# A change to a kernel

A Trainium2 kernel in raw Bass. Each change is traced through the code before it is run; then its result is given, and at the end why.

## The inputs

From the reference program:

~~~python
D_MODEL = 1024
BATCH = 1
SEQ = 256
DEPTH = 2
MIX_A = 512
SGU_GROUPS = 4
SGU_DG = MIX_A // SGU_GROUPS
CHUNK = 128
N_Q_HEADS = 8
N_KV_HEADS = 2
HEAD_DIM = 64
GQ = N_Q_HEADS // N_KV_HEADS
MIX_B = N_Q_HEADS * HEAD_DIM
MIX_WIDTH = MIX_A + MIX_B
WINDOW = 128
BLOCK = 128
N_BUCKETS = 32
MAX_DISTANCE = 128
D_FF = 2816
IN_COLS = 2 * MIX_A + MIX_B + 2 * N_KV_HEADS * HEAD_DIM
EPS = 1e-6
NEG_INF = -1e30
kernel_name = "hybrid_sgu_swa_macaron_encoder"
_drawn_inputs = setup_inputs
def setup_inputs(seed: int = 0) -> dict:
    key = jax.random.key(seed)
    ks = jax.random.split(key, 20)
    f = jnp.float32
    nrm = lambda k, shape, scale: jax.random.normal(k, shape, f) * scale
    gain = lambda k, shape: 1.0 + 0.05 * jax.random.normal(k, shape, f)
    return {
        "x": jax.random.normal(ks[0], (BATCH, SEQ, D_MODEL), f),
        "ffn1_norm": gain(ks[1], (DEPTH, D_MODEL)),
        "ffn1_w_in": nrm(ks[2], (DEPTH, D_MODEL, 2 * D_FF), D_MODEL ** -0.5),
        "ffn1_w_out": nrm(ks[3], (DEPTH, D_FF, D_MODEL), D_FF ** -0.5),
        "mix_norm": gain(ks[4], (DEPTH, D_MODEL)),
        "w_mix_in": nrm(ks[5], (DEPTH, D_MODEL, IN_COLS), D_MODEL ** -0.5),
        "sgu_norm": gain(ks[6], (DEPTH, MIX_A)),
        "sgu_w": nrm(ks[7], (DEPTH, SGU_GROUPS, CHUNK, CHUNK), 0.5 * CHUNK ** -0.5),
        "sgu_b": gain(ks[8], (DEPTH, SGU_GROUPS, CHUNK)),
        "q_norm": gain(ks[9], (DEPTH, HEAD_DIM)),
        "k_norm": gain(ks[10], (DEPTH, HEAD_DIM)),
        "sink": nrm(ks[11], (DEPTH, N_Q_HEADS), 0.5),
        "rel_bias": nrm(ks[12], (N_BUCKETS, N_Q_HEADS), 0.5),
        "w_mix_out": nrm(ks[13], (DEPTH, MIX_WIDTH, D_MODEL), MIX_WIDTH ** -0.5),
        "ffn2_norm": gain(ks[14], (DEPTH, D_MODEL)),
        "ffn2_w_in": nrm(ks[15], (DEPTH, D_MODEL, 2 * D_FF), D_MODEL ** -0.5),
        "ffn2_w_out": nrm(ks[16], (DEPTH, D_FF, D_MODEL), D_FF ** -0.5),
    }
def setup_inputs(seed=0):
    import zlib
    import numpy as np
    out = dict(_drawn_inputs(seed))
    spreads = {}
    factors = {'sgu_norm': 3.929, 'q_norm': 8.0, 'k_norm': 8.0, 'sink': 8.0}
    for name, (base, spread) in spreads.items():
        noise = np.random.default_rng([zlib.crc32(name.encode()), seed]).standard_normal(out[name].shape)
        drawn = base * np.exp(spread * noise) if base else spread * noise
        out[name] = __import__('jax').numpy.asarray(drawn.astype(out[name].dtype))
    for name, factor in factors.items():
        out[name] = (out[name] * factor).astype(out[name].dtype)
    return out
~~~

## The kernel

This version passes the check below. Parts that the changes do not touch are left out, as marked.

~~~python
from contextlib import ExitStack
import numpy as np
import concourse.bass as bass
from concourse import mybir
F32 = mybir.dt.float32
F32R = mybir.dt.float32r
BF16 = mybir.dt.bfloat16
ACT = mybir.ActivationFunctionType
ALU = mybir.AluOpType
AX_X = mybir.AxisListType.X
P = 128
EPS = 1e-6
NEG_INF = -1e30
WINDOW = 128
N_BUCKETS = 32
MAX_DISTANCE = 128
SLOTS = 6
RAW = 3
UNIT = 2048
FC = 256
LAYER_POS = 78
EMPTY = 44
BIAS_AFTER = 4
LAYER_UNITS = LAYER_POS - 1
FFN_BASE = (0, 45)
POS_KV, POS_Q, POS_V, POS_U, POS_OUT = 33, 34, 36, 38, 40
OUT_TILES = (4, 6, 0, 2)
RAW_UNITS = tuple(len([p for p in range(LAYER_POS) if p % RAW == r and p != EMPTY]) for r in range(RAW))
def nth(p):
    return p if p < EMPTY else p - 1
def pos_in(f, c, u):
    return FFN_BASE[f] + (u if c == 0 else 3 * c - 1 + u)
def pos_out(f, c):
    return FFN_BASE[f] + (3 * c + 4 if c < 10 else 32)
def bucket_of(rel):
    nb = N_BUCKETS // 2
    n = np.abs(rel)
    exact = nb // 2
    large = exact + (np.log(np.maximum(n, 1).astype(np.float32) / exact)
                     / np.log(MAX_DISTANCE / exact) * (nb - exact)).astype(np.int32)
    return (rel > 0).astype(np.int32) * nb + np.where(n < exact, n, np.minimum(large, nb - 1))
def by_tokens(v):
    return v.rearrange("p k (i n) -> p k i n", n=32)
def by_channel(v):
    return v.rearrange("p (i k n) -> p k i n", i=4, n=32)
def h_as_loaded(v, kk):
    return v.rearrange("p (i t k n) -> p k t i n", i=4, t=2, k=2)[:, kk, :, :, :]
def h_as_tokens(v):
    return v.rearrange("p (t i n) -> p t i n", t=2, i=4)
def runs_of_buckets():
    rel = np.arange(-WINDOW, WINDOW + 1)
    b = bucket_of(rel)
    cuts = [0] + [i for i in range(1, len(b)) if b[i] != b[i - 1]] + [len(b)]
    return [(int(rel[a]), int(rel[z - 1]) + 1, int(b[a])) for a, z in zip(cuts, cuts[1:])]
FILLS = ["k0", "k1", "q0", "q1", "p0a", "p0b", "p1a", "p1b", "p2a", "p2b", "p3a", "p3b"]
ROW_HALVES = (slice(0, 64), slice(64, 128))
BY_ACT = [n for n in FILLS if not n.endswith("b")]
BY_DVE = [n for n in FILLS if n.endswith("b") or n[0] in "kq"]
PROJ = ["KV", "Q", "V", "U"]
TAKEN = ["KV0", "KV1", "Q0", "Q1", "V0", "V1", "U0", "U1"]
NORMED = ["K0", "K1", "Q0", "Q1", "V0", "V1"]
def encoder(nc, x, ffn1_norm, ffn1_w_in, ffn1_w_out, mix_norm, w_mix_in, sgu_norm, sgu_w, sgu_b,
            q_norm, k_norm, sink, rel_bias, w_mix_out, ffn2_norm, ffn2_w_in, ffn2_w_out, out):
    _, S, D = x.shape
    DEPTH = ffn1_w_in.shape[0]
    DFF = ffn1_w_out.shape[1]
    NCH = DFF // FC
    MIX_A = sgu_norm.shape[1]
    NG = sgu_w.shape[1]
    HD = q_norm.shape[1]
    NH = sink.shape[1]
    KT = D // P
# ... lines 73 to 76 left out
    mix_out = w_mix_out.rearrange("l (k p) n -> l p k n", p=P)
    x_tiles = x.rearrange("b (t p) d -> (b t) p d", p=P)
    out_tiles = out.rearrange("b (t p) d -> (b t) p d", p=P)
    RELS = 2 * S - 1
    COPIES = 16
    h_rows = nc.dram_tensor("h_rows", (P, 2 * FC), F32, kind="Internal").ap()
    a_rows = nc.dram_tensor("a_rows", (DEPTH, 2, P, MIX_A), F32, kind="Internal").ap()
    bias_rows = nc.dram_tensor("bias_rows", (NH, COPIES, RELS), F32, kind="Internal").ap()
    with ExitStack() as ctx:
        def sb(name, shape, dt=F32):
            return ctx.enter_context(nc.sbuf_tensor(name, shape, dt))
        def bank(name):
            return ctx.enter_context(nc.psum_tensor(name, [P, 512], F32))
        def sem(name):
            return ctx.enter_context(nc.semaphore(name))
# ... lines 92 to 97 left out
        hT_hi = sb("hT_hi", [P, 2, 2, S], F32R)
        hT_lo = sb("hT_lo", [P, 2, 2, S], F32R)
# ... lines 100 to 115 left out
        h_blocks, h_turns, h_cols = small[:, 2:4, :].rearrange("p t n -> p (t n)"), qs[:, 0, :], gv[:, 0, :]
# ... lines 117 to 122 left out
        NROW = 60
# ... lines 124 to 126 left out
        G_Q, G_K, G_B = 3 * KT, 3 * KT + 1, 3 * KT + 2
# ... lines 128 to 142 left out
        U = [bank("U0"), bank("U1")]
        TR = [bank("TR0"), bank("TR1")]
        GU = (U, TR)
        acc = [[bank("C0"), bank("C1")], [bank("D0"), bank("D1")]]
        C0, C1 = acc[0]
        PROJ_BANK = {"KV0": U[0], "KV1": U[1], "Q0": C0, "Q1": C1, "V0": U[0], "V1": U[1],
                     "U0": acc[1][0], "U1": U[0]}
        PV, SG = acc[1][1], U[1]
# ... lines 151 to 169 left out
        gu_ready = sem("gu_ready")
        silu_done = sem("silu_done")
        h_done = sem("h_done")
        h_turned = sem("h_turned")
        h_stored = sem("h_stored")
        h_loaded = sem("h_loaded")
        hT_psum = sem("hT_psum")
        hT_hi_done = sem("hT_hi_done")
        hT_lo_done = sem("hT_lo_done")
        acc_ready = sem("acc_ready")
        half_sum = sem("half_sum")
        quarter_sum = sem("quarter_sum")
        part_added = sem("part_added")
# ... lines 183 to 219 left out
        def n_unit(L, p, j=0):
            return L * LAYER_UNITS + j * 6 + (nth(p) + 1)
        def n_used(L, p, j=0):
            return L * LAYER_UNITS + j * 6 + (SLOTS + nth(p) + 1)
        def n_slot_free(L, p, j=0):
            if p < SLOTS:
                return L * LAYER_UNITS + (p + 1)
            return n_used(L, p - SLOTS if p - SLOTS != EMPTY else p - 2 * SLOTS, j)
        def n_raw_free(L, p, j=0):
            if p < RAW:
                return L * LAYER_UNITS + (p + 1)
            q = p - RAW if p - RAW != EMPTY else p - 2 * RAW
            return L * LAYER_UNITS + j * 6 + (RAW + nth(q) + 1)
        def n_loaded(L, p, j=0):
            k = p // RAW - (1 if p > EMPTY and p % RAW == EMPTY % RAW else 0)
            return L * (32 * RAW_UNITS[p % RAW]) + j * 64 + 32 * (k + 1)
        def n_ffn(L, f, c, t, j=0):
            return L * (4 * NCH) + j * 4 + (2 * NCH * f + 2 * c + t + 1)
        def n_gu(L, f, c, j=0):
            return L * (2 * NCH) + j * 2 + (NCH * f + c + 1)
        def n_turned(L, f, c, j=0):
            return L * (2 * (NCH - 1)) + j * 2 + ((NCH - 1) * f + c + 1)
        def n_hT(L, f, t):
            return L * 4 + (2 * f + t + 1)
        def n_tran(L, q, t, half):
            return L * 12 + (4 * q + 2 * t + half + 1)
        def n_x_new(L, ph, t, half):
            return L * 12 + (4 * (ph + 1) + 2 * t + half + 1)
        def n_inv(L, q, t):
            return L * 6 + (2 * q + t + 1)
        def n_of(L, names, name):
            return L * len(names) + (names.index(name) + 1)
        block = ctx.enter_context(nc.Block())
        @block.sync
        def _(sp):
            def load(L, p, parts, j=0):
                sp.wait_ge(lo_ready, n_raw_free(L, p, j))
                sp.sem_inc(turns_sp, 1)
                dst = raw[:, p % RAW, :]
                for d, s in parts(dst):
                    sp.dma_start(d, s).then_inc(unit_loaded[p % RAW], 16)
            def load_in(L, f, c, u, j=0):
                def parts(dst):
                    d = dst.rearrange("p (k g n) -> p k g n", k=4, g=2)
                    for g in range(2):
                        cols = bass.ds(j * (2 * FC) + (g * DFF + c * FC), FC)
                        yield d[:, :, g, :], w_in[f][bass.ds(L, 1), :, 4 * u:4 * u + 4, cols][0]
                load(L, pos_in(f, c, u), parts, j)
            def load_first(L, u, parts=(0, 1)):
                if 0 in parts:
                    sp.wait_ge(lo_ready, n_raw_free(L, u))
                    sp.sem_inc(turns_sp, 1)
                d = raw[:, u, :].rearrange("p (k g n) -> p k g n", k=4, g=2)
                for part in parts:
                    landed, ks = (first_loaded, unit_loaded)[part][u], slice(2 * part, 2 * part + 2)
                    for g in range(2):
                        sp.dma_start(d[:, ks, g, :], w_in[0][L, :, 4 * u + 2 * part:4 * u + 2 * part + 2,
                                                             g * DFF:g * DFF + FC]).then_inc(landed, 16)
            def load_out(L, f, c, j=0):
                def parts(dst):
                    for kk in range(2):
                        yield (dst[:, kk * D:(kk + 1) * D],
                               w_out[f][bass.ds(L, 1), :, bass.ds(j * 4 + (2 * c + kk), 1), :][0, :, 0, :])
                load(L, pos_out(f, c), parts, j)
            def load_mix(L, p, col, width, k0):
                def parts(dst):
                    n = UNIT // width // 2
                    d = dst.rearrange("p (k n) -> p k n", n=width)
                    for i in range(2):
                        yield (d[:, i * n:(i + 1) * n, :],
                               mix_in[bass.ds(L, 1), :, k0 + i * n:k0 + (i + 1) * n, col:col + width][0])
                load(L, p, parts)
            def load_mix_out(L, i):
                def parts(dst):
                    for kk in range(2):
                        yield dst[:, kk * D:(kk + 1) * D], mix_out[bass.ds(L, 1), :, OUT_TILES[i] + kk, :][0]
                load(L, POS_OUT + i, parts)
            def store_a(L, t):
                sp.wait_ge(a_turned, L * 2 + (t + 1))
                sp.dma_start(a_rows[L, t], qs[:, t, :]).then_inc(a_stored, 16)
            def load_a(L, t):
                sp.wait_ge(a_stored, L * 32 + 16 * (t + 1))
                for j in range(4):
                    src = bass.AP(a_rows.tensor, (2 * L + t) * P * MIX_A + j * P,
                                  [[MIX_A, 32], [32 * MIX_A, 4], [1, P]])
                    sp.dma_start(gv[32 * j:32 * j + 32, t, :].rearrange("p (i n) -> p i n", i=4), src
                                 ).then_inc(a_loaded[t], 16)
            def store_h(L, f, c, j=0):
                sp.wait_ge(h_turned, n_turned(L, f, c, j))
                sp.dma_start(h_rows, h_turns).then_inc(h_stored, 16)
            def load_h(L, f, c, j=0):
                sp.wait_ge(h_stored, 16 * n_turned(L, f, c, j))
                for g in range(4):
                    src = bass.AP(h_rows.tensor, g * P, [[2 * FC, 32], [32 * 2 * FC, 4], [1, P]])
                    sp.dma_start(h_cols[32 * g:32 * g + 32, :].rearrange("p (i n) -> p i n", i=4), src
                                 ).then_inc(h_loaded, 16)
            def ffn_weights(L, f, after):
                def chunk(c, j=0):
                    load_in(L, f, c + 1, 0, j)
                    load_in(L, f, c + 1, 1, j)
                    store_h(L, f, c - 1, j)
                    load_h(L, f, c - 1, j)
                    load_out(L, f, c, j)
                load_in(L, f, 1, 0)
                load_in(L, f, 1, 1)
                load_out(L, f, 0)
                with sp.Fori(0, 4) as j:
                    chunk(1, j)
                    chunk(2, j)
                chunk(9)
                load_out(L, f, 10)
                if after is not None:
                    after()
                store_h(L, f, 9)
                load_h(L, f, 9)
            sp.dma_start(xs[:, 0, :], x_tiles[0]).then_inc(x_loaded[0], 16)
            load_first(0, 0)
            load_first(0, 1, (0,))
            sp.dma_start(xs[:, 1, :], x_tiles[1]).then_inc(x_loaded[1], 16)
            load_first(0, 1, (1,))
            for L in range(DEPTH):
                ffn_weights(L, 0, lambda: load_mix(L, POS_KV, 3 * MIX_A, 4 * HD, 0))
                for i, (p, col) in enumerate([(POS_Q, 2 * MIX_A), (POS_V, MIX_A), (POS_U, 0)]):
                    for u in range(2):
                        load_mix(L, p + u, col, MIX_A, 4 * u)
                for i in range(3):
                    load_mix_out(L, i)
                store_a(L, 0)
                load_mix_out(L, 3)
                load_a(L, 0)
                store_a(L, 1)
                load_in(L, 1, 0, 0)
                load_a(L, 1)
                load_in(L, 1, 0, 1)
                ffn_weights(L, 1, (lambda: load_first(L + 1, 0)) if L < DEPTH - 1 else None)
                if L < DEPTH - 1:
                    load_first(L + 1, 1)
            for t, half in ((0, 0), (0, 1), (1, 0)):
                sp.wait_ge(x_new, n_x_new(DEPTH - 1, 2, t, half))
                cols = slice(half * 512, (half + 1) * 512)
                sp.dma_start(out_tiles[t][:, cols], xs[:, t, cols]).then_inc(stored, 16)
            sp.wait_ge(x_new, n_x_new(DEPTH - 1, 2, 1, 1))
            sp.dma_start(out_tiles[1][:, 512:768], xs[:, 1, 512:768]).then_inc(stored, 16)
            sp.wait_ge(stored, 80)
        @block.gpsimd
        def _(pool):
            steps = 0
            def step(ins):
                nonlocal steps
                steps += 1
                ins.then_inc(pool_step, 1)
                pool.wait_ge(pool_step, steps)
# ... lines 372 to 375 left out
            pool.memset(mhalf[:, :], -0.5).then_inc(consts_ready, 1)
            def rsqrt(L, dst, src, tmp, n, width):
                pool.sem_inc(turns_pool, 1)
                step(pool.tensor_scalar(tmp, src, 1.0 / n, EPS, ALU.mult, ALU.add))
                return pool.tensor_tensor(dst, tmp, mhalf[:, 0:width], ALU.pow)
            def inverse_rms(L, q, t):
                pool.wait_ge(ms_done, n_inv(L, q, t))
                rsqrt(L, inv[:, t:t + 1], ms[:, t:t + 1], mean[:, 30 + t:31 + t], D, 1).then_inc(inv_done, 1)
            def norm(L, name, c0, groups, n):
                pool.wait_ge(sums_done, n_of(L, NORMED, name))
                rsqrt(L, rstd[:, c0:c0 + groups], sums[:, c0:c0 + groups], mean[:, c0:c0 + groups], n,
                      groups).then_inc(rstd_done, 1)
# ... lines 388 to 431 left out
        def _(act):
            def split(L, p, j=0):
                act.wait_ge(unit_loaded[p % RAW], n_loaded(L, p, j))
                act.wait_ge(units_used, n_slot_free(L, p, j))
                act.activation(w_hi[:, p % SLOTS, :], raw[:, p % RAW, :], ACT.Copy).then_inc(hi_ready, 1)
            def split_first(L, p):
                act.wait_ge(first_loaded[p], 32 * (L + 1))
                act.wait_ge(units_used, n_slot_free(L, p))
                act.activation(w_hi[:, p, 0:UNIT // 2], raw[:, p, 0:UNIT // 2], ACT.Copy).then_inc(half_hi, 1)
            def split_rest(L, p):
                act.wait_ge(unit_loaded[p], n_loaded(L, p))
                act.activation(w_hi[:, p, UNIT // 2:], raw[:, p, UNIT // 2:], ACT.Copy).then_inc(hi_ready, 1)
            def silu(L, f, c, t, j=0):
                if t == 0:
                    act.wait_ge(gu_ready, n_gu(L, f, c, j))
                else:
                    act.wait_ge(units_used, n_used(L, pos_in(f, c, 1), j))
                if c == 0:
                    act.wait_ge(inv_done, n_inv(L, 2 * f, t))
                act.activation(gate[:, t, :], GU[c % 2][t][:, 0:FC], ACT.Silu, scale=inv[:, t:t + 1]).then_inc(silu_done, 1)
            def take_hT(L, f, t):
                act.wait_ge(hT_psum, n_hT(L, f, t))
                act.activation(hT_hi[:, 0, :, t * P:(t + 1) * P],
                               TR[t][:, 0:FC].rearrange("p (k n) -> p k n", k=2), ACT.Copy).then_inc(hT_hi_done, 1)
            def round_h(L, f, c, j=0):
                act.wait_ge(h_loaded, 64 * n_turned(L, f, c, j))
                for kk in range(2):
                    act.activation(h_as_tokens(hT_hi[:, c % 2, kk, :]), h_as_loaded(h_cols, kk), ACT.Copy
                                   ).then_inc(hT_hi_done, 1)
            def sum_squares(L, ph, t):
                if ph < 0:
                    act.wait_ge(x_loaded[t], 16)
                else:
                    act.wait_ge(x_new, n_x_new(L, ph, t, 1))
                if ph >= 0 or t == 1:
                    act.wait_ge(ms_done, n_inv(L, ph + 1, t) - 1)
                act.activation(sq[:, :].bitcast(BF16), xs[:, t, :], ACT.Square, accum_out=ms[:, t:t + 1]).then_inc(ms_done, 1)
            def take_xT(L, q, t, halves=(0, 1)):
                for half in halves:
                    act.wait_ge(xg_done, n_tran(L, q, t, half))
                    act.activation(xT_hi[:, 4 * half:4 * half + 4, t * P:(t + 1) * P],
                                   xg[:, half, :].rearrange("p (k n) -> p k n", k=4), ACT.Copy).then_inc(xT_hi_done, 1)
            def ffn(L, f, after):
                def chunk(c, j=0):
                    split(L, pos_in(f, c + 1, 0), j)
                    round_h(L, f, c - 1, j)
                    split(L, pos_in(f, c + 1, 1), j)
                    silu(L, f, c, 0, j)
                    silu(L, f, c, 1, j)
                    split(L, pos_out(f, c), j)
                split(L, pos_in(f, 1, 0))
                silu(L, f, 0, 0)
                if L == 0 and f == 0:
                    sum_squares(0, -1, 1)
                    silu(L, f, 0, 1)
                    split(L, pos_in(f, 1, 1))
                else:
                    split(L, pos_in(f, 1, 1))
                    silu(L, f, 0, 1)
                split(L, pos_out(f, 0))
                chunk(1)
                with act.Fori(0, 4) as j:
                    chunk(2, j)
                    chunk(3, j)
                split(L, pos_out(f, 10))
                round_h(L, f, 9)
                silu(L, f, 10, 0)
                if after is not None:
                    split(L, after[0])
                elif L < DEPTH - 1:
                    split_first(L + 1, 0)
                    split_rest(L + 1, 0)
                take_hT(L, f, 0)
                if after is not None:
                    split(L, after[1])
                elif L < DEPTH - 1:
                    split_first(L + 1, 1)
                    split_rest(L + 1, 1)
                silu(L, f, 10, 1)
                take_hT(L, f, 1)
                if after is None and L == DEPTH - 1:
                    act.wait_ge(x_new, n_x_new(L, 2, 1, 1) + 1)
                    act.dma_start(out_tiles[1][:, 768:1024], xs[:, 1, 768:1024]).then_inc(stored, 16)
                    return
                sum_squares(L, 2 * f, 0)
                if after is None:
                    if L < DEPTH - 1:
                        take_xT(L, 3, 0)
                else:
                    take_xT(L, 1, 0)
                    split(L, after[2])
                sum_squares(L, 2 * f, 1)
# ... lines 524 to 533 left out
            def take_squares(L, name, n):
                t = int(name[-1])
                if name == "K0":
                    act.wait_ge(ms_done, n_inv(L, 1, 1))
                else:
                    act.wait_ge(sums_done, n_of(L, NORMED, NORMED[NORMED.index(name) - 1]))
                act.activation(sq[:, 0:n], PROJ_BANK[name.replace("K", "KV")][:, 0:n], ACT.Square,
                               scale=inv[:, t:t + 1]).then_inc(sq_done, 1)
            def squares_v(L, t):
                act.wait_ge(sums_done, n_of(L, NORMED, NORMED[NORMED.index(f"V{t}") - 1]))
                act.wait_ge(proj_taken, n_of(L, TAKEN, f"V{t}"))
                act.activation(sq[:, :], gv[:, t, :], ACT.Square).then_inc(sq_done, 1)
            def evacuate(L, name, dst, width=512, scale=1.0):
                n = FILLS.index(name)
                act.wait_ge(tr_filled, n_of(L, FILLS, name))
                src = TR[n % 2][:, 0:width]
                if len(dst.shape) == 3:
                    src = src.rearrange("p (k n) -> p k n", k=dst.shape[1])
                act.activation(dst, src, ACT.Copy, scale=scale).then_inc(tr_act, 1)
            def take_o(L, t):
                act.wait_ge(pv_ready, L * 4 + (2 * t + 2))
                act.activation(xT_hi[:, 4:8, t * P:(t + 1) * P], PV[:, :].rearrange("p (k n) -> p k n", k=4),
                               ACT.Copy).then_inc(o_hi_done, 1)
            def take_a(L, t):
                act.wait_ge(a_loaded[t], (L + 1) * 64)
                act.activation(by_tokens(xT_hi[:, 0:4, t * P:(t + 1) * P]), by_channel(gv[:, t, :]),
                               ACT.Copy).then_inc(a_hi_done, 1)
# ... lines 561 to 628 left out
        def _(dve):
            steps = 0
            def step(ins):
                nonlocal steps
                steps += 1
                ins.then_inc(dve_step, 1)
                dve.wait_ge(dve_step, steps)
            def split(L, p, j=0):
                dve.wait_ge(hi_ready, n_unit(L, p, j))
                dve.tensor_tensor(w_lo[:, p % SLOTS, :], raw[:, p % RAW, :], w_hi[:, p % SLOTS, :].bitcast(F32),
                                  ALU.subtract).then_inc(lo_ready, 1)
            def split_first(L, p):
                dve.wait_ge(half_hi, L * 2 + (p + 1))
                dve.tensor_tensor(w_lo[:, p, 0:UNIT // 2], raw[:, p, 0:UNIT // 2], w_hi[:, p, 0:UNIT // 2].bitcast(F32),
                                  ALU.subtract).then_inc(half_lo, 1)
            def split_rest(L, p):
                dve.wait_ge(hi_ready, n_unit(L, p))
                dve.tensor_tensor(w_lo[:, p, UNIT // 2:], raw[:, p, UNIT // 2:], w_hi[:, p, UNIT // 2:].bitcast(F32),
                                  ALU.subtract).then_inc(lo_ready, 1)
            def multiply(L, f, c, t, j=0):
                dve.wait_ge(silu_done, n_ffn(L, f, c, t, j))
                up, silu_ = GU[c % 2][t][:, FC:2 * FC], gate[:, t, :]
                if c == 10:
                    dve.scalar_tensor_tensor(out=h[:, t, :], in0=up, scalar=0.5, in1=silu_, op0=ALU.mult, op1=ALU.mult
                                             ).then_inc(h_done, 1)
                    return
                for kk in range(2):
                    to = h_blocks.rearrange("p (g t k n) -> p t k g n", g=4, t=2, k=2)[:, t, kk, :, :]
                    last = dve.scalar_tensor_tensor(out=to, in0=up[:, kk * P:(kk + 1) * P].rearrange("p (g n) -> p g n", g=4),
                                                    scalar=0.5,
                                                    in1=silu_[:, kk * P:(kk + 1) * P].rearrange("p (g n) -> p g n", g=4),
                                                    op0=ALU.mult, op1=ALU.mult)
                last.then_inc(h_done, 1)
            def turn_h(L, f, c, j=0):
                dve.wait_ge(h_done, n_ffn(L, f, c, 1, j))
                dve.transpose(h_turns, h_blocks).then_inc(h_turned, 1)
            def rest_h(L, f, c, j=0):
                for kk in range(2):
                    dve.wait_ge(hT_hi_done, n_ffn(L, f, c, kk, j))
                    dve.tensor_tensor(h_as_tokens(hT_lo[:, c % 2, kk, :]), h_as_loaded(h_cols, kk),
                                      h_as_tokens(hT_hi[:, c % 2, kk, :]).bitcast(F32), ALU.subtract).then_inc(hT_lo_done, 1)
            def take_hT(L, f, t):
                dve.wait_ge(hT_hi_done, n_ffn(L, f, 10, t))
                cols = slice(t * P, (t + 1) * P)
                dve.tensor_tensor(hT_lo[:, 0, :, cols], TR[t][:, 0:FC].rearrange("p (k n) -> p k n", k=2),
                                  hT_hi[:, 0, :, cols].bitcast(F32), ALU.subtract).then_inc(hT_lo_done, 1)
            def residual(L, ph, t):
                if t == 0:
# ... lines 677 to 679 left out
                else:
                    if ph == 2 and L == DEPTH - 1:
                        dve.wait_ge(units_used, n_used(L, pos_out(1, 9)))
                        xq = xs[:, 1, 768:1024]
                        dve.scalar_tensor_tensor(out=xq, in0=acc[1][1][:, 256:512], scalar=inv[:, 1:2], in1=xq,
# ... lines 685 to 687 left out
                for half in range(2):
                    if t == 1 and half == 1 and ph == 2 and L == DEPTH - 1:
                        for q in range(2):
                            if q == 0:
                                dve.wait_ge(quarter_sum, 1)
                            else:
                                dve.wait_ge(units_used, n_used(L, pos_out(1, 10)))
                            xq = xs[:, 1, 512 + 256 * q:768 + 256 * q]
                            dve.scalar_tensor_tensor(out=xq, in0=(acc[1][1], U[0])[q][:, 0:256],
# ... lines 697 to 705 left out
            def take_xg(L, q, t, half):
                g0 = {0: 2 * KT, 1: 0, 2: KT, 3: 2 * KT}[q]
                dve.wait_ge(xT_psum, n_tran(L, q, t, half))
                if t == 1:
                    dve.wait_ge(xT_lo_done, n_tran(L, q, 0, half))
                gain = gcur[:, g0 + 4 * half:g0 + 4 * half + 4].unsqueeze(2).to_broadcast([P, 4, P])
                dve.tensor_tensor(xg[:, half, :].rearrange("p (k n) -> p k n", k=4),
                                  TR[half][:, :].rearrange("p (k n) -> p k n", k=4), gain, ALU.mult).then_inc(xg_done, 1)
            def take_xT_lo(L, q, t, half):
                dve.wait_ge(xT_hi_done, n_tran(L, q, t, half))
                ks, cols = slice(4 * half, 4 * half + 4), slice(t * P, (t + 1) * P)
                dve.tensor_tensor(xT_lo[:, ks, cols], xg[:, half, :].rearrange("p (k n) -> p k n", k=4),
                                  xT_hi[:, ks, cols].bitcast(F32), ALU.subtract).then_inc(xT_lo_done, 1)
            def take_xT(L, q, t):
                for half in range(2):
                    take_xg(L, q, t, half)
                for half in range(2):
                    take_xT_lo(L, q, t, half)
            def layer_gains(L):
                for c, src in ((0, 2 * KT), (KT, 4 * KT), (2 * KT, KT)):
                    dve.tensor_copy(gcur[:, c:c + KT], gall[:, bass.ds(L * KT + src, KT)])
                dve.tensor_scalar(gcur[:, G_Q:G_Q + 1], gall[:, bass.ds(L + 48, 1)], float(HD) ** -0.5, None, ALU.mult)
                dve.tensor_copy(gcur[:, G_K:G_K + 1], gall[:, bass.ds(L + 50, 1)])
                step(dve.tensor_copy(gcur[:, G_B:G_B + NG], gall[:, bass.ds(L * NG + 52, NG)]))
            def ffn(L, f, after):
                def chunk(c, j=0):
                    split(L, pos_in(f, c + 1, 0), j)
                    rest_h(L, f, c - 1, j)
                    if L == 0 and f == 0 and c == 1:
                        dve.wait_ge(rows_T, 2)
                        step(dve.tensor_copy(gall[:, 2 * KT:NROW], C0[:, 2 * KT:NROW]))
                        dve.sem_inc(gain_taken, 1)
                    split(L, pos_in(f, c + 1, 1), j)
                    multiply(L, f, c, 0, j)
                    multiply(L, f, c, 1, j)
                    turn_h(L, f, c, j)
                    split(L, pos_out(f, c), j)
                split(L, pos_in(f, 1, 0))
                multiply(L, f, 0, 0)
                if L == 0 and f == 0:
                    multiply(L, f, 0, 1)
                    turn_h(L, f, 0)
                    split(L, pos_in(f, 1, 1))
                else:
                    split(L, pos_in(f, 1, 1))
                    multiply(L, f, 0, 1)
                    turn_h(L, f, 0)
                split(L, pos_out(f, 0))
                chunk(1)
                with dve.Fori(0, 4) as j:
                    chunk(2, j)
                    chunk(3, j)
                if f == 0:
                    layer_gains(L)
                split(L, pos_out(f, 10))
                rest_h(L, f, 9)
                multiply(L, f, 10, 0)
                if after is not None:
                    split(L, after[0])
                elif L < DEPTH - 1:
                    split_first(L + 1, 0)
                    split_rest(L + 1, 0)
                take_hT(L, f, 0)
                multiply(L, f, 10, 1)
                if after is not None:
                    split(L, after[1])
                elif L < DEPTH - 1:
                    split_first(L + 1, 1)
                    split_rest(L + 1, 1)
                take_hT(L, f, 1)
                residual(L, 2 * f, 0)
                if after is None:
                    if L < DEPTH - 1:
                        take_xT(L, 3, 0)
                else:
                    take_xT(L, 1, 0)
                residual(L, 2 * f, 1)
                if after is not None:
                    split(L, after[2])
            def sum_of(L, name, c0, groups, n):
                dve.wait_ge(sq_done, n_of(L, NORMED, name))
                dve.tensor_reduce(sums[:, c0:c0 + groups], sq[:, 0:groups * n].rearrange("p (g n) -> p g n", g=groups),
                                  AX_X, ALU.add).then_inc(sums_done, 1)
            def scale_k(L, t):
                dve.wait_ge(rstd_done, n_of(L, NORMED, f"K{t}"))
                for g in range(2):
                    last = dve.tensor_scalar(kd[:, t, g, :].rearrange("p (a d) -> p a d", a=2),
                                             kv[:, t, g * HD:(g + 1) * HD].unsqueeze(1).to_broadcast([P, 2, HD]),
                                             rstd[:, 2 * t + g:2 * t + g + 1], None, ALU.mult)
                last.then_inc(k_normed, 1)
            def scale_q(L, t):
                dve.wait_ge(rstd_done, n_of(L, NORMED, f"Q{t}"))
                qv = qs[:, t, :].rearrange("p (h d) -> p h d", h=NH)
                dve.tensor_tensor(qv, qv, rstd[:, 4 + 8 * t:12 + 8 * t].unsqueeze(2).to_broadcast([P, NH, HD]),
                                  ALU.mult).then_inc(q_normed, 1)
# ... lines 801 to 824 left out
            def evacuate(L, name, dst):
                n = FILLS.index(name)
                dve.wait_ge(tr_filled, n_of(L, FILLS, name))
                dve.tensor_copy(dst, TR[n % 2][:, :].rearrange("p (k n) -> p k n", k=8)).then_inc(tr_dve, 1)
            def evacuate_lo(L, name, dst, hi, gain):
                n = FILLS.index(name)
                dve.wait_ge(tr_act, n_of(L, BY_ACT, name))
                dve.scalar_tensor_tensor(out=dst, in0=TR[n % 2][:, 0:dst.shape[1] * P].rearrange("p (k n) -> p k n", n=P),
                                         scalar=gain, in1=hi.bitcast(F32), op0=ALU.mult, op1=ALU.subtract
                                         ).then_inc(tr_dve, 1)
# ... lines 835 to 845 left out
            def take_o_lo(L, t):
                dve.wait_ge(o_hi_done, L * 2 + (t + 1))
                cols = slice(t * P, (t + 1) * P)
                dve.tensor_tensor(xT_lo[:, 4:8, cols], PV[:, :].rearrange("p (k n) -> p k n", k=4),
                                  xT_hi[:, 4:8, cols].bitcast(F32), ALU.subtract).then_inc(o_lo_done, 1)
# ... lines 851 to 863 left out
            def take_a_lo(L, t):
                dve.wait_ge(a_hi_done, L * 2 + (t + 1))
                cols = slice(t * P, (t + 1) * P)
                dve.tensor_tensor(by_tokens(xT_lo[:, 0:4, cols]), by_channel(gv[:, t, :]),
                                  by_tokens(xT_hi[:, 0:4, cols]).bitcast(F32), ALU.subtract).then_inc(a_lo_done, 1)
# ... lines 869 to 943 left out
        def _(pe):
            def split_ready(L, p, j=0):
                pe.wait_ge(lo_ready, L * LAYER_UNITS + j * 6 + (RAW + nth(p) + 1))
            def products(outs, x_hi, x_lo, slot, cols, start, stop, reopened=False):
                for out_, c in zip(outs, cols):
                    pe.matmul(out_, x_hi, w_hi[:, slot, c], start=start, stop=False, skip_group_check=reopened)
                    pe.matmul(out_, x_hi, w_lo[:, slot, c], start=False, stop=False, skip_group_check=reopened)
                for out_, c in zip(outs, cols):
                    last = pe.matmul(out_, x_lo, w_hi[:, slot, c], start=False, stop=stop, skip_group_check=reopened)
                return last
# ... lines 954 to 968 left out
            def sum_out(L, p, t, lhs_hi, lhs_lo, start, stop, j=0):
                split_ready(L, p, j)
                for kk in range(2):
                    last = products([acc[t][0][:, :], acc[t][1][:, :]], lhs_hi(kk), lhs_lo(kk), p % SLOTS,
                                    [slice(kk * D + n * 512, kk * D + (n + 1) * 512) for n in range(2)],
                                    start and kk == 0, stop and kk == 1)
                if t == 1:
                    last.then_inc(units_used, 1)
                return last
            def transpose_x(L, q, t, halves=(0, 1)):
                for half in halves:
                    for i in range(4):
                        k = 4 * half + i
                        last = pe.transpose(TR[half][:, i * P:(i + 1) * P], xs[:, t, k * P:(k + 1) * P], ident[:, :])
                    last.then_inc(xT_psum, 1)
            def enter_first():
                def product(t, k, w_of):
                    kk = k % 4
                    return pe.matmul(U[t][:, :], xT_hi[:, k, t * P:(t + 1) * P], w_of[:, k // 4, kk * 512:(kk + 1) * 512],
                                     start=k == 0 and w_of is w_hi, stop=False)
                def high_high(t, ks):
                    for k in ks:
                        product(t, k, w_hi)
                def high_low(t, ks):
                    for k in ks:
                        last = product(t, k, w_lo)
                    return last
                def low_high(t, ks, stop=False):
                    for k in ks:
                        last = pe.matmul(U[t][:, :], xT_lo[:, k, t * P:(t + 1) * P],
                                         w_hi[:, k // 4, (k % 4) * 512:(k % 4 + 1) * 512],
                                         start=False, stop=stop and k == KT - 1)
                    return last
# ... lines 1002 to 1036 left out
            def last_columns():
                L, slot = DEPTH - 1, pos_out(1, 10) % SLOTS
                for q, to in enumerate((acc[1][1][:, 0:256], U[0][:, 0:256])):
                    if q == 0:
                        pe.wait_ge(part_added, 1)
                    for kk in range(2):
# ... lines 1043 to 1046 left out
                        last = pe.matmul(to, h_lo, w_hi[:, slot, c], start=False, stop=kk == 1, skip_group_check=q == 0)
                    last.then_inc(quarter_sum if q == 0 else units_used, 1)
            def ffn(L, f):
                def enter(c, t, u, j=0):
                    last = project(L, pos_in(f, c, u), t, u, GU[c % 2][t][:, :], 2 * FC, j)
                    if t == 0 and u == 1:
                        last.then_inc(gu_ready, 1)
                def enter_entry(t, u):
                    pe.wait_ge(xT_lo_done, n_tran(L, 2 * f, t, u))
                    enter(0, t, u)
                def transpose_h(t):
                    pe.wait_ge(h_done, n_ffn(L, f, 10, t))
                    for kk in range(2):
                        last = pe.transpose(TR[t][:, kk * P:(kk + 1) * P], h[:, t, kk * P:(kk + 1) * P], ident[:, :])
                    last.then_inc(hT_psum, 1)
                def leave(c, t, j=0, stop=False):
                    pe.wait_ge(hT_lo_done, n_ffn(L, f, c, t if c == 10 else 1, j))
                    cols = slice(t * P, (t + 1) * P)
                    last = sum_out(L, pos_out(f, c), t, lambda kk: hT_hi[:, c % 2, kk, cols],
                                   lambda kk: hT_lo[:, c % 2, kk, cols], c == 0, stop or c == 10, j)
                    if t == 0 and c == 10:
                        last.then_inc(acc_ready, 1)
                def chunk(c, j=0):
                    for u in range(2):
                        for t in range(2):
                            if c >= 2 and u == 0:
                                pe.wait_ge(h_done, n_ffn(L, f, c - 2, t, j))
                            if L == 0 and f == 0 and c == 1 and u == 1 and t == 1:
                                other_rows()
                            enter(c, t, u, j)
                    if L == 0 and f == 0 and c == 1:
                        pe.wait_ge(gain_taken, 2)
                    leave(c - 1, 0, j)
                    leave(c - 1, 1, j)
# ... lines 1081 to 1184 left out
            def tiles(v, t):
                return [v[:, t, i * P:(i + 1) * P] for i in range(4)]
            def mix_out_of(L, i, t):
                cols = slice(t * P, (t + 1) * P)
                return sum_out(L, POS_OUT + i, t, lambda kk: xT_hi[:, OUT_TILES[i] + kk, cols],
                               lambda kk: xT_lo[:, OUT_TILES[i] + kk, cols], i == 0, i == 3)
            def warm_up(n, tile):
                for _ in range(n):
                    pe.matmul(C1[:, 0:P], tile, tile, start=True, stop=True)
            def other_rows():
                pe.wait_ge(rows_loaded, 16 * 2)
                pe.wait_ge(head_rows_loaded, 16 * 3)
                pe.wait_ge(gain_taken, 1)
                pe.transpose(C0[:, 0:NROW], rows, ident[0:NROW, 0:NROW]).then_inc(rows_T, 1)
# ... lines 1199 to 1272 left out
_INS = ["x", "ffn1_norm", "ffn1_w_in", "ffn1_w_out", "mix_norm", "w_mix_in", "sgu_norm", "sgu_w", "sgu_b",
        "q_norm", "k_norm", "sink", "rel_bias", "w_mix_out", "ffn2_norm", "ffn2_w_in", "ffn2_w_out"]
def kernel(**inputs):
# ... lines 1276 to 1281 left out
    for name in _INS:
        a = _np.ascontiguousarray(inputs[name])
        arrays[f"in_{name}_dram"] = a
        args.append(nc.dram_tensor(f"in_{name}_dram", a.shape, _mybir.dt.from_np(a.dtype), kind="ExternalInput").ap())
    args.append(nc.dram_tensor("out_0_dram", arrays["in_x_dram"].shape, _mybir.dt.float32, kind="ExternalOutput").ap())
# ... lines 1287 to 1290 left out
~~~

## The check

Each version is built for the chip and then run in the instruction-level simulator with its race detector on. The run must end, and the outputs must be finite and agree with the reference within bounds. A version can fail by a data race, a semaphore race, a deadlock, NaN or inf, wrong values, a read of memory that it has not written, or a refusal by the build. The simulator fills memory that was never written with NaN and refuses most reads of bytes that still belong to an earlier tile.

## Change 1, to the kernel above

~~~diff
--- before.py
+++ after.py
@@ -47,6 +47,10 @@
     return v.rearrange("p (i t k n) -> p k t i n", i=4, t=2, k=2)[:, kk, :, :, :]
 def h_as_tokens(v):
     return v.rearrange("p (t i n) -> p t i n", t=2, i=4)
+def h0_as_loaded(v, t):
+    return v.rearrange("p (t i k n) -> p t k i n", i=4, t=2, k=2)[:, t, :, :, :]
+def h0_as_tokens(v, t):
+    return v[:, 0, :, t * P:(t + 1) * P].rearrange("p k (i n) -> p k i n", n=32)
 def runs_of_buckets():
     rel = np.arange(-WINDOW, WINDOW + 1)
     b = bucket_of(rel)
@@ -80,6 +84,7 @@
     RELS = 2 * S - 1
     COPIES = 16
     h_rows = nc.dram_tensor("h_rows", (P, 2 * FC), F32, kind="Internal").ap()
+    h_rows_0 = nc.dram_tensor("h_rows_0", (2, P, FC), F32, kind="Internal").ap()
     a_rows = nc.dram_tensor("a_rows", (DEPTH, 2, P, MIX_A), F32, kind="Internal").ap()
     bias_rows = nc.dram_tensor("bias_rows", (NH, COPIES, RELS), F32, kind="Internal").ap()
     with ExitStack() as ctx:
@@ -237,8 +242,10 @@
             return L * (4 * NCH) + j * 4 + (2 * NCH * f + 2 * c + t + 1)
         def n_gu(L, f, c, j=0):
             return L * (2 * NCH) + j * 2 + (NCH * f + c + 1)
-        def n_turned(L, f, c, j=0):
-            return L * (2 * (NCH - 1)) + j * 2 + ((NCH - 1) * f + c + 1)
+        def n_turned(L, f, c, t=0, j=0):
+            return L * (2 * NCH) + j * 2 + (NCH * f + (t + 1 if c == 0 else c + 2))
+        def n_landed(L, f, c, t=0, j=0):
+            return 64 * n_turned(L, f, c, t, j)
         def n_hT(L, f, t):
             return L * 4 + (2 * f + t + 1)
         def n_tran(L, q, t, half):
@@ -304,41 +311,25 @@
                                   [[MIX_A, 32], [32 * MIX_A, 4], [1, P]])
                     sp.dma_start(gv[32 * j:32 * j + 32, t, :].rearrange("p (i n) -> p i n", i=4), src
                                  ).then_inc(a_loaded[t], 16)
-            def store_h(L, f, c, j=0):
-                sp.wait_ge(h_turned, n_turned(L, f, c, j))
-                sp.dma_start(h_rows, h_turns).then_inc(h_stored, 16)
-            def load_h(L, f, c, j=0):
-                sp.wait_ge(h_stored, 16 * n_turned(L, f, c, j))
-                for g in range(4):
-                    src = bass.AP(h_rows.tensor, g * P, [[2 * FC, 32], [32 * 2 * FC, 4], [1, P]])
-                    sp.dma_start(h_cols[32 * g:32 * g + 32, :].rearrange("p (i n) -> p i n", i=4), src
-                                 ).then_inc(h_loaded, 16)
-            def ffn_weights(L, f, after):
+            def ffn_weights(L, f):
                 def chunk(c, j=0):
                     load_in(L, f, c + 1, 0, j)
                     load_in(L, f, c + 1, 1, j)
-                    store_h(L, f, c - 1, j)
-                    load_h(L, f, c - 1, j)
                     load_out(L, f, c, j)
-                load_in(L, f, 1, 0)
-                load_in(L, f, 1, 1)
-                load_out(L, f, 0)
+                chunk(0)
                 with sp.Fori(0, 4) as j:
                     chunk(1, j)
                     chunk(2, j)
                 chunk(9)
                 load_out(L, f, 10)
-                if after is not None:
-                    after()
-                store_h(L, f, 9)
-                load_h(L, f, 9)
             sp.dma_start(xs[:, 0, :], x_tiles[0]).then_inc(x_loaded[0], 16)
             load_first(0, 0)
             load_first(0, 1, (0,))
             sp.dma_start(xs[:, 1, :], x_tiles[1]).then_inc(x_loaded[1], 16)
             load_first(0, 1, (1,))
             for L in range(DEPTH):
-                ffn_weights(L, 0, lambda: load_mix(L, POS_KV, 3 * MIX_A, 4 * HD, 0))
+                ffn_weights(L, 0)
+                load_mix(L, POS_KV, 3 * MIX_A, 4 * HD, 0)
                 for i, (p, col) in enumerate([(POS_Q, 2 * MIX_A), (POS_V, MIX_A), (POS_U, 0)]):
                     for u in range(2):
                         load_mix(L, p + u, col, MIX_A, 4 * u)
@@ -351,9 +342,10 @@
                 load_in(L, 1, 0, 0)
                 load_a(L, 1)
                 load_in(L, 1, 0, 1)
-                ffn_weights(L, 1, (lambda: load_first(L + 1, 0)) if L < DEPTH - 1 else None)
+                ffn_weights(L, 1)
                 if L < DEPTH - 1:
-                    load_first(L + 1, 1)
+                    for u in range(2):
+                        load_first(L + 1, u)
             for t, half in ((0, 0), (0, 1), (1, 0)):
                 sp.wait_ge(x_new, n_x_new(DEPTH - 1, 2, t, half))
                 cols = slice(half * 512, (half + 1) * 512)
@@ -453,11 +445,32 @@
                 act.wait_ge(hT_psum, n_hT(L, f, t))
                 act.activation(hT_hi[:, 0, :, t * P:(t + 1) * P],
                                TR[t][:, 0:FC].rearrange("p (k n) -> p k n", k=2), ACT.Copy).then_inc(hT_hi_done, 1)
+            def store_h(L, f, c, j=0):
+                act.wait_ge(h_turned, n_turned(L, f, c, 0, j))
+                act.dma_start(h_rows, h_turns).then_inc(h_stored, 16)
+            def load_h(L, f, c, j=0):
+                act.wait_ge(h_stored, 16 * n_turned(L, f, c, 0, j))
+                for g in range(4):
+                    src = bass.AP(h_rows.tensor, g * P, [[2 * FC, 32], [32 * 2 * FC, 4], [1, P]])
+                    act.dma_start(h_cols[32 * g:32 * g + 32, :].rearrange("p (i n) -> p i n", i=4), src
+                                  ).then_inc(h_loaded, 16)
             def round_h(L, f, c, j=0):
-                act.wait_ge(h_loaded, 64 * n_turned(L, f, c, j))
+                act.wait_ge(h_loaded, n_landed(L, f, c, 0, j))
                 for kk in range(2):
                     act.activation(h_as_tokens(hT_hi[:, c % 2, kk, :]), h_as_loaded(h_cols, kk), ACT.Copy
                                    ).then_inc(hT_hi_done, 1)
+            def store_h0(L, f, t):
+                act.wait_ge(h_turned, n_turned(L, f, 0, t))
+                act.dma_start(h_rows_0[t], h_turns[:, t * FC:(t + 1) * FC]).then_inc(h_stored, 16)
+            def load_h0(L, f, t):
+                act.wait_ge(h_stored, 16 * n_turned(L, f, 0, t))
+                for g in range(4):
+                    src = bass.AP(h_rows_0.tensor, t * P * FC + g * 64, [[FC, 32], [32 * FC, 4], [1, 64]])
+                    act.dma_start(h_cols[32 * g:32 * g + 32, t * FC:(t + 1) * FC].rearrange("p (i n) -> p i n", i=4), src
+                                  ).then_inc(h_loaded, 16)
+            def round_h0(L, f, t):
+                act.wait_ge(h_loaded, n_landed(L, f, 0, t))
+                act.activation(h0_as_tokens(hT_hi, t), h0_as_loaded(h_cols, t), ACT.Copy).then_inc(hT_hi_done, 1)
             def sum_squares(L, ph, t):
                 if ph < 0:
                     act.wait_ge(x_loaded[t], 16)
@@ -473,26 +486,42 @@
                                    xg[:, half, :].rearrange("p (k n) -> p k n", k=4), ACT.Copy).then_inc(xT_hi_done, 1)
             def ffn(L, f, after):
                 def chunk(c, j=0):
-                    split(L, pos_in(f, c + 1, 0), j)
-                    round_h(L, f, c - 1, j)
+                    if c == 1:
+                        load_h0(L, f, 1)
+                        round_h0(L, f, 0)
+                        split(L, pos_in(f, 2, 0))
+                        round_h0(L, f, 1)
+                    else:
+                        load_h(L, f, c - 1, j)
+                        split(L, pos_in(f, c + 1, 0), j)
+                        round_h(L, f, c - 1, j)
                     split(L, pos_in(f, c + 1, 1), j)
                     silu(L, f, c, 0, j)
                     silu(L, f, c, 1, j)
                     split(L, pos_out(f, c), j)
+                    store_h(L, f, c, j)
                 split(L, pos_in(f, 1, 0))
                 silu(L, f, 0, 0)
                 if L == 0 and f == 0:
                     sum_squares(0, -1, 1)
+                    store_h0(L, f, 0)
                     silu(L, f, 0, 1)
                     split(L, pos_in(f, 1, 1))
+                    store_h0(L, f, 1)
+                    load_h0(L, f, 0)
+                    split(L, pos_out(f, 0))
                 else:
                     split(L, pos_in(f, 1, 1))
+                    store_h0(L, f, 0)
                     silu(L, f, 0, 1)
-                split(L, pos_out(f, 0))
+                    split(L, pos_out(f, 0))
+                    store_h0(L, f, 1)
+                    load_h0(L, f, 0)
                 chunk(1)
                 with act.Fori(0, 4) as j:
                     chunk(2, j)
                     chunk(3, j)
+                load_h(L, f, 9)
                 split(L, pos_out(f, 10))
                 round_h(L, f, 9)
                 silu(L, f, 10, 0)
@@ -653,7 +682,10 @@
                                              ).then_inc(h_done, 1)
                     return
                 for kk in range(2):
-                    to = h_blocks.rearrange("p (g t k n) -> p t k g n", g=4, t=2, k=2)[:, t, kk, :, :]
+                    if c == 0:
+                        to = h_blocks.rearrange("p (t g k n) -> p t k g n", g=4, t=2, k=2)[:, t, kk, :, :]
+                    else:
+                        to = h_blocks.rearrange("p (g t k n) -> p t k g n", g=4, t=2, k=2)[:, t, kk, :, :]
                     last = dve.scalar_tensor_tensor(out=to, in0=up[:, kk * P:(kk + 1) * P].rearrange("p (g n) -> p g n", g=4),
                                                     scalar=0.5,
                                                     in1=silu_[:, kk * P:(kk + 1) * P].rearrange("p (g n) -> p g n", g=4),
@@ -662,6 +694,14 @@
             def turn_h(L, f, c, j=0):
                 dve.wait_ge(h_done, n_ffn(L, f, c, 1, j))
                 dve.transpose(h_turns, h_blocks).then_inc(h_turned, 1)
+            def turn_h0(L, f, t):
+                dve.wait_ge(h_done, n_ffn(L, f, 0, t))
+                cols = slice(t * FC, (t + 1) * FC)
+                dve.transpose(h_turns[:, cols], h_blocks[:, cols]).then_inc(h_turned, 1)
+            def rest_h0(L, f, t):
+                dve.wait_ge(hT_hi_done, n_ffn(L, f, 0, t))
+                dve.tensor_tensor(h0_as_tokens(hT_lo, t), h0_as_loaded(h_cols, t), h0_as_tokens(hT_hi, t).bitcast(F32),
+                                  ALU.subtract).then_inc(hT_lo_done, 1)
             def rest_h(L, f, c, j=0):
                 for kk in range(2):
                     dve.wait_ge(hT_hi_done, n_ffn(L, f, c, kk, j))
@@ -729,8 +769,13 @@
                 step(dve.tensor_copy(gcur[:, G_B:G_B + NG], gall[:, bass.ds(L * NG + 52, NG)]))
             def ffn(L, f, after):
                 def chunk(c, j=0):
-                    split(L, pos_in(f, c + 1, 0), j)
-                    rest_h(L, f, c - 1, j)
+                    if c == 1:
+                        rest_h0(L, f, 0)
+                        rest_h0(L, f, 1)
+                        split(L, pos_in(f, 2, 0))
+                    else:
+                        split(L, pos_in(f, c + 1, 0), j)
+                        rest_h(L, f, c - 1, j)
                     if L == 0 and f == 0 and c == 1:
                         dve.wait_ge(rows_T, 2)
                         step(dve.tensor_copy(gall[:, 2 * KT:NROW], C0[:, 2 * KT:NROW]))
@@ -742,14 +787,15 @@
                     split(L, pos_out(f, c), j)
                 split(L, pos_in(f, 1, 0))
                 multiply(L, f, 0, 0)
+                turn_h0(L, f, 0)
                 if L == 0 and f == 0:
                     multiply(L, f, 0, 1)
-                    turn_h(L, f, 0)
+                    turn_h0(L, f, 1)
                     split(L, pos_in(f, 1, 1))
                 else:
                     split(L, pos_in(f, 1, 1))
                     multiply(L, f, 0, 1)
-                    turn_h(L, f, 0)
+                    turn_h0(L, f, 1)
                 split(L, pos_out(f, 0))
                 chunk(1)
                 with dve.Fori(0, 4) as j:
@@ -1060,7 +1106,7 @@
                         last = pe.transpose(TR[t][:, kk * P:(kk + 1) * P], h[:, t, kk * P:(kk + 1) * P], ident[:, :])
                     last.then_inc(hT_psum, 1)
                 def leave(c, t, j=0, stop=False):
-                    pe.wait_ge(hT_lo_done, n_ffn(L, f, c, t if c == 10 else 1, j))
+                    pe.wait_ge(hT_lo_done, n_ffn(L, f, c, t if c in (0, 10) else 1, j))
                     cols = slice(t * P, (t + 1) * P)
                     last = sum_out(L, pos_out(f, c), t, lambda kk: hT_hi[:, c % 2, kk, cols],
                                    lambda kk: hT_lo[:, c % 2, kk, cols], c == 0, stop or c == 10, j)
~~~

### Trace

1. The hunks in order.
- `h0_as_loaded` and `h0_as_tokens` add per-token-half views.
- `h_rows_0`, shape (2, P, FC), is a new DRAM scratch.
- `n_turned` gains `t` and counts NCH = 11 turns per FFN. `n_landed` is 64 times that.
- The SP queue loses `store_h`/`load_h` and the `after` callback. `chunk(0)` replaces three loads, and the KV and next-layer loads follow `ffn_weights`.
- ACT gains `store_h`, `load_h`, `store_h0`, `load_h0` and `round_h0`. These touch `h_stored`, `h_loaded`, `h_turns` (`qs[:, 0, :]`), `h_cols` (`gv[:, 0, :]`) and `hT_hi`. Its `ffn` is reordered.
- DVE writes `h_blocks` in (t g k n) order for c = 0 and gains `turn_h0` and `rest_h0`. Its `ffn` is reordered.
- PE `leave` waits per t for c = 0.

2. Is the new layout right? At c = 0 the column of `h_blocks` is 256t + 64g + 32k + n. The 32x32 block transpose puts token 32i + n, channel 128k + 32g + a at partition 32i + a of that column. `load_h0` reads `t * P * FC + g * 64` with `[[FC, 32], [32 * FC, 4], [1, 64]]`. So `h_cols[32g + a, 256t + 64i + 32k + n]` holds that value. `h0_as_loaded` reads (t i k n) as k, i, n and `h0_as_tokens` writes token 32i + n in row k. The shapes agree at [P, 2, 4, 32], and the last source offset, 32768 + 192 + 127·256 + 63, stays within 65536. The mapping is right.

3. Do the counts agree? In layer 0, f = 0, `n_turned` gives 1 and 2 for c = 0, t = 0 and 1, then c + 2 for the rest: c = 1 gives 3, c = 9 gives 11. Inside the Fori, c = 1 with j = 0, 1, 3 gives 3, 5, 9, which fits two turns per trip. FFN 1 begins at 12 and layer 1 at 23. There are two `turn_h0` and nine `turn_h`, so 11 increments match. `hT_hi_done` and `hT_lo_done` still rise by two at c = 0, now per t. `leave(0, 0)` waits for 1 and `leave(0, 1)` for 2; each reads only its `cols`. These thresholds close.

4. Can the engines block each other? In FFN (0, 0), ACT does split of position 2, `silu(0,0)`, `sum_squares`, then `store_h0(0)`, which needs `h_turned >= 1`. DVE does split, `multiply(0,0)`, `turn_h0(0)`, which depend on nothing later in ACT. Then `silu(0,1)` feeds `multiply(0,1)` and `turn_h0(1)`, ahead of DVE's split of position 3. ACT's split of position 3 therefore precedes `store_h0(1)` harmlessly. In chunk 1 DVE places both `rest_h0` before its split of position 5. ACT does `round_h0(0)`, split 5, `round_h0(1)`; position 5's slot wait is the first-use case `p + 1` in `n_slot_free`, and no DVE split of 5 is needed for `round_h0(1)`. For f = 1, position 50 depends on position 38's use, which is in the mixer. No cycle appears in the printed lines.

5. Do the SP removals strand a wait? The weight order remains 2, 3, 4, 5, 6, 7. Load 5 waits for raw slot 2 freed by position 2's `lo_ready`. The KV load at position 33 follows position 32 in the same order. `load_first(L + 1, ...)` remains after the last out load. ACT issues every transfer before its matching round: `load_h(L, f, 9)` precedes `round_h(L, f, 9)`. Nothing removed lacks a replacement.

6. Are the buffers safe against reuse? `turn_h(1)` overwrites `h_turns` after DVE has passed `rest_h0(1)`, which follows `round_h0(1)`, which waits for all 128 of `h_loaded`; the loads behind it follow both stores. `store_h(1)` uses the other scratch, `h_rows`. `load_h(1)` overwrites `h_cols` only after `h_turned` reaches 3, and that turn follows both `rest_h0` in DVE order. These close for a fully arrived count. They do not settle intermediate counts.

7. What does `h_stored` mean when `load_h0(L, f, 0)` waits? In FFN (0, 0) the ACT lines run `store_h0(L, f, 0)`, `silu(L, f, 0, 1)`, a split, `store_h0(L, f, 1)`, `load_h0(L, f, 0)`. Both stores do `.then_inc(h_stored, 16)`, with no wait on `h_stored` between them. The load waits `16 * n_turned(L, f, 0, 0)` = 16, while up to 32 can arrive. Could the second store wait for the first indirectly? It waits `h_turned >= 2`, produced by a DVE transpose of the other columns, which does not depend on the first store landing. So no.

8. Does a common issuing queue supply that order? The Trainium skill's page DMA: Bandwidth & Descriptors states that a DMA's +16 is the sum of per-engine completions, that completion is not FIFO per issuing engine, and that two DMAs in flight on one semaphore can satisfy the earlier threshold before the earlier data has landed. Hence 16 may be, for example, 10 from t = 0 and 6 from t = 1. The load of `h_rows_0[0]` may then read rows that store 0 has not written. The else branch has the same sequence, with `split(L, pos_out(f, 0))` in place of a wait.

9. Does the same occur on `h_loaded`? `load_h0(L, f, 0)` issues four increments of 16. `chunk(1)` then begins with `load_h0(L, f, 1)`, four more, before `round_h0(L, f, 0)` waits for 64. `load_h0(1)` waits for `h_stored >= 32`, which shows both stores landed but nothing of the first four loads. Eight transfers can be in flight, up to 128, so increments of t = 1 can meet the wait of 64. `round_h0(0)` may then read part of `h_cols[:, 0:256]` before it lands. Both shared counts occur in every FFN.

10. Did the earlier lines leave such a wait? Their `load_h` waits for `16 * n_turned` before another store can be issued, and the next store needs a later turn behind `round_h` and `rest_h`. One group at a time was outstanding. `a_loaded[t]`, `x_loaded[t]` and `first_loaded[u]` are separate per piece, and `store_a(L, 1)` follows `load_a(L, 0)`'s wait. The later `store_h`/`load_h` on ACT retain this serial form: `store_h(c)` comes after `round_h(c - 1)` has waited for everything issued. Only chunk 0 breaks it.

11. Remaining places: the new ACT transfers touch DRAM and SBUF only, without a cast or transpose, and the DVE operands begin at partition 0. The left-out parts of `project` and `residual` do not bear on the finding. The faults rank as follows: first the `h_stored >= 16` wait, with two stores outstanding; then `h_loaded >= 64`, with eight loads outstanding. Either may also expose unlanded data, but the ambiguous wait is met first and is fixed by issue order on every run. The forecast is a semaphore race.

Verdict before the run: it fails with a semaphore race (chance of passing: 5 in 100).

### Result

The version failed with a semaphore race.

~~~text
SemaphoreRace: Activation (I-1020) waits for semaphore $127 h_stored >= 16, which can be met by Activation (I-1010) (incremented it to 16) and also by Activation (I-1018) (incremented it to 32): on hardware the wait may pass after either.
~~~

## Trying a fix

Steps 7 and 8 hold: I-1020 is `load_h0(L, f, 0)`'s wait for `h_stored >= 16`; I-1010 is store 0, I-1018 store 1. The repair must place that wait before `store_h0(L, f, 1)` in both branches, and, for step 9, `round_h0(L, f, 0)` before `load_h0(L, f, 1)`.

~~~diff
--- before.py
+++ after.py
@@ -488,6 +488,6 @@
                 def chunk(c, j=0):
                     if c == 1:
+                        round_h0(L, f, 0)
                         load_h0(L, f, 1)
-                        round_h0(L, f, 0)
                         split(L, pos_in(f, 2, 0))
                         round_h0(L, f, 1)
@@ -508,6 +508,6 @@
                     silu(L, f, 0, 1)
                     split(L, pos_in(f, 1, 1))
+                    load_h0(L, f, 0)
                     store_h0(L, f, 1)
-                    load_h0(L, f, 0)
                     split(L, pos_out(f, 0))
                 else:
@@ -516,6 +516,6 @@
                     silu(L, f, 0, 1)
                     split(L, pos_out(f, 0))
+                    load_h0(L, f, 0)
                     store_h0(L, f, 1)
-                    load_h0(L, f, 0)
                 chunk(1)
                 with act.Fori(0, 4) as j:
~~~

Each uncounted increment now comes from a transfer issued behind the wait: store 1 after `h_stored >= 16`, the second four loads after `h_loaded >= 64`. No total changes. The moved waits need only store 0 and its own loads, so no cycle appears, and the halves of `h_cols` stay disjoint. The main risk is a second fault in left-out lines that the first race hid. Chance of passing: 88 in 100.

The patched version passed the check.

The run confirms that the patched version passes in the simulator; it was not run on a chip. The patch cures the fault but adds order: store 1 now waits for store 0, and the second four loads for the first, so both overlaps go. The "must place" of the try is too strong, since a semaphore per half would do too. No run tested the `h_loaded` hunk alone, so its need rests on the wait rule and not on a run.

## Why change 1 failed

For a wait for at least a count, an increment that it does not count is safe when it is ordered after the wait or after the increments counted; store 1's was ordered after neither. The settled wait rule and the Trainium skill's page on DMA give this, and by that page a chip is exposed too (not run). Before the change, SP's next store needed a later turn, behind `round_h` and `rest_h`, so one store was outstanding.

The trace in hindsight. The forecast was right. Steps 7 and 8 decided it and hold on that point. One phrase in step 8 is wrong: the else branch's `split(L, pos_out(f, 0))` stands where the other branch has `split(L, pos_in(f, 1, 1))`, not in place of a wait, and neither branch of the failing version waits on `h_stored` between the stores. The finding does not rest on that phrase. Recounted: 11 turns per FFN, 12 and 23 as the next starts, 65535 as the last source offset, 128 for eight loads.

Step 9's wait for `h_loaded >= 64` with eight loads outstanding is not named by the message, and no run showed it. The patched version lacks it, because `round_h0(L, f, 0)` now waits before `load_h0(L, f, 1)` issues. Its pass also settles, for the simulator, the layout of step 2, and it shows that the patched order does not deadlock. Step 4's claim for the failing order had rested partly on left-out PE lines.

To carry over. When a change splits one DMA into pieces issued before the first piece is waited for, check whether the pieces share a semaphore with a threshold below their total. Give each piece its own count and recount the thresholds that remain on the old one, or wait once for the total of all pieces, or wait for each piece before the next is issued and accept the lost overlap.
